# Scratch buffers for the Strassen weight sums in the FFN down projection, and the release points of the raw weight quarters

A Trainium2 kernel in raw Bass, reviewed for correctness before it was run.

## The reference

~~~python
import math
import jax, jax.numpy as jnp
from jax import lax
import numpy as np
D_MODEL = 1024
BATCH = 1
SEQ = 512
DEPTH = 2
DEC_BATCH = 8
DEC_SEQ = 1
PAST_LEN = 4096
PAGE_SIZE = 128
N_MIXERS = 2
N_ML = (DEPTH + 1) // 2
N_GD = DEPTH // 2
N_MEM = 256
D_FF = 2816
FFN_RES = 0.5
EPS = 1e-6
ML_HEADS = 4
ML_DV = D_MODEL // ML_HEADS
ML_DQK = ML_DV // 2
ML_CHUNK = 64
ML_PROJ = 2 * ML_HEADS * ML_DQK + 2 * D_MODEL + 2 * ML_HEADS
GD_HEADS = 8
GD_DK = 128
GD_DV = D_MODEL // GD_HEADS
GD_CONV = 4
GD_CHUNK = 64
GD_QKV = 2 * GD_HEADS * GD_DK + GD_HEADS * GD_DV
GD_PROJ = GD_QKV + GD_HEADS * GD_DV + 2 * GD_HEADS
XA_HEADS = 4
XA_DH = D_MODEL // XA_HEADS
kernel_name = 'hybrid_mlstm_gdn_macaron_memory_step'
def rms_norm(x, g):
    xf = x.astype(jnp.float32)
    y = xf * lax.rsqrt(jnp.mean(xf * xf, axis=-1, keepdims=True) + EPS)
    return (y * g.astype(jnp.float32)).astype(x.dtype)
def head_rms(x, g):
    y = x * lax.rsqrt(jnp.mean(x * x, axis=-1, keepdims=True) + EPS)
    return y * g.astype(jnp.float32)
def l2_normalize(x):
    return x * lax.rsqrt(jnp.sum(x * x, axis=-1, keepdims=True) + EPS)
def swiglu(h, w_gate, w_up, w_down):
    return (jax.nn.silu(h @ w_gate) * (h @ w_up)) @ w_down
def pad_time(a, pad, value):
    if pad == 0:
        return a
    widths = [(0, 0)] * a.ndim
    widths[1] = (0, pad)
    return jnp.pad(a, widths, constant_values=value)
def chunk_layout(length, chunk):
    c = min(chunk, length)
    n_chunks = -(-length // c)
    return c, n_chunks, n_chunks * c - length
def to_chunks(a, n_chunks, c):
    b = a.shape[0]
    return jnp.moveaxis(a.reshape((b, n_chunks, c) + a.shape[2:]), 1, 0)
def from_chunks(a, length):
    n_chunks, b, c = a.shape[:3]
    return jnp.moveaxis(a, 0, 1).reshape((b, n_chunks * c) + a.shape[3:])[:, :length]
def mlstm_chunked(q, k, v, i_pre, log_f, C0, n0, m0):
    length = q.shape[1]
    c, n_chunks, pad = chunk_layout(length, ML_CHUNK)
    xs = (pad_time(q, pad, 0.0), pad_time(k, pad, 0.0), pad_time(v, pad, 0.0),
          pad_time(i_pre, pad, -jnp.inf), pad_time(log_f, pad, 0.0))
    xs = tuple(to_chunks(a, n_chunks, c) for a in xs)
    incl = jnp.tril(jnp.ones((c, c), dtype=bool))
    def step(carry, inp):
        C, nv, m = carry
        qc, kc, vc, ic, fc = [jnp.moveaxis(a, 2, 1) for a in inp]
        b = jnp.cumsum(fc, axis=-1)
        a_inter = b + m[..., None]
        dmat = jnp.where(incl, b[..., :, None] - b[..., None, :] + ic[..., None, :], -jnp.inf)
        m_t = jnp.maximum(a_inter, jnp.max(dmat, axis=-1))
        w_inter = jnp.exp(a_inter - m_t)
        s_qk = jnp.einsum('bhtd,bhsd->bhts', qc, kc) * jnp.exp(dmat - m_t[..., None])
        num = w_inter[..., None] * jnp.einsum('bhtd,bhde->bhte', qc, C) + jnp.einsum('bhts,bhse->bhte', s_qk, vc)
        den = w_inter * jnp.einsum('bhtd,bhd->bht', qc, nv) + jnp.sum(s_qk, axis=-1)
        h = num / jnp.maximum(jnp.abs(den), jnp.exp(-m_t))[..., None]
        m_new = m_t[..., -1]
        w_k = jnp.exp(b[..., -1:] - b + ic - m_new[..., None])
        carry_decay = jnp.exp(b[..., -1] + m - m_new)
        C_new = carry_decay[..., None, None] * C + jnp.einsum('bhs,bhsd,bhse->bhde', w_k, kc, vc)
        n_new = carry_decay[..., None] * nv + jnp.einsum('bhs,bhsd->bhd', w_k, kc)
        return (C_new, n_new, m_new), jnp.moveaxis(h, 1, 2)
    (C, nv, m), hs = lax.scan(step, (C0, n0, m0), xs)
    return from_chunks(hs, length), C, nv, m
def gdn_chunked(q, k, v, beta, log_g, S0):
    length = q.shape[1]
    c, n_chunks, pad = chunk_layout(length, GD_CHUNK)
    xs = tuple(to_chunks(pad_time(a, pad, 0.0), n_chunks, c) for a in (q, k, v, beta, log_g))
    incl = jnp.tril(jnp.ones((c, c), dtype=bool))
    strict = jnp.tril(jnp.ones((c, c), dtype=bool), -1)
    eye = jnp.eye(c, dtype=jnp.float32)
    def step(S, inp):
        qc, kc, vc, bc, gc = [jnp.moveaxis(a, 2, 1) for a in inp]
        gam = jnp.cumsum(gc, axis=-1)
        decay = jnp.exp(jnp.where(incl, gam[..., :, None] - gam[..., None, :], -jnp.inf))
        kk = jnp.einsum('bhtd,bhsd->bhts', kc, kc)
        a_mat = jnp.where(strict, bc[..., :, None] * kk * decay, 0.0) + eye
        u = lax.linalg.triangular_solve(a_mat, bc[..., None] * vc, left_side=True, lower=True, unit_diagonal=True)
        w = lax.linalg.triangular_solve(a_mat, (bc * jnp.exp(gam))[..., None] * kc,
                                        left_side=True, lower=True, unit_diagonal=True)
        u = u - jnp.einsum('bhtd,bhde->bhte', w, S)
        qk = jnp.einsum('bhtd,bhsd->bhts', qc, kc) * decay
        o = jnp.einsum('bhtd,bhde->bhte', qc * jnp.exp(gam)[..., None], S) + jnp.einsum('bhts,bhse->bhte', qk, u)
        g_last = gam[..., -1]
        k_dec = kc * jnp.exp(g_last[..., None] - gam)[..., None]
        S_new = jnp.exp(g_last)[..., None, None] * S + jnp.einsum('bhsd,bhse->bhde', k_dec, u)
        return S_new, jnp.moveaxis(o, 1, 2)
    S, os_ = lax.scan(step, S0, xs)
    return from_chunks(os_, length), S
def mlstm_mixer(h, w_in, b_i, b_f, g_head, w_out, C0, n0, m0):
    bsz, length, _ = h.shape
    f32 = jnp.float32
    hq = ML_HEADS * ML_DQK
    p = h @ w_in
    q, k, v, o, ig, fg = jnp.split(
        p, [hq, 2 * hq, 2 * hq + D_MODEL, 2 * hq + 2 * D_MODEL, 2 * hq + 2 * D_MODEL + ML_HEADS], axis=-1)
    q = q.astype(f32).reshape(bsz, length, ML_HEADS, ML_DQK)
    k = k.astype(f32).reshape(bsz, length, ML_HEADS, ML_DQK) * ML_DQK ** -0.5
    v = v.astype(f32).reshape(bsz, length, ML_HEADS, ML_DV)
    i_pre = ig.astype(f32) + b_i.astype(f32)
    log_f = jax.nn.log_sigmoid(fg.astype(f32) + b_f.astype(f32))
    hh, C, n, m = mlstm_chunked(q, k, v, i_pre, log_f, C0.astype(f32), n0.astype(f32), m0.astype(f32))
    hh = head_rms(hh, g_head.reshape(ML_HEADS, ML_DV)).reshape(bsz, length, D_MODEL)
    out = (hh * jax.nn.sigmoid(o.astype(f32))).astype(h.dtype)
    return out @ w_out, C, n, m
def gdn_mixer(h, conv_prev, w_in, conv_w, a_log, dt_bias, g_out, w_out, S0):
    bsz, length, _ = h.shape
    f32 = jnp.float32
    p = h @ w_in
    qkv, z, b_pre, a_pre = jnp.split(p, [GD_QKV, GD_QKV + D_MODEL, GD_QKV + D_MODEL + GD_HEADS], axis=-1)
    ext = jnp.concatenate([conv_prev.astype(qkv.dtype), qkv], axis=1)
    conv = ext[:, 0:length] * conv_w[0]
    for j in range(1, GD_CONV):
        conv = conv + ext[:, j:j + length] * conv_w[j]
    conv = jax.nn.silu(conv).astype(f32)
    new_conv = ext[:, length:]
    q, k, v = jnp.split(conv, [GD_HEADS * GD_DK, 2 * GD_HEADS * GD_DK], axis=-1)
    q = l2_normalize(q.reshape(bsz, length, GD_HEADS, GD_DK)) * GD_DK ** -0.5
    k = l2_normalize(k.reshape(bsz, length, GD_HEADS, GD_DK))
    v = v.reshape(bsz, length, GD_HEADS, GD_DV)
    beta = jax.nn.sigmoid(b_pre.astype(f32))
    log_g = -jnp.exp(a_log.astype(f32)) * jax.nn.softplus(a_pre.astype(f32) + dt_bias.astype(f32))
    o, S = gdn_chunked(q, k, v, beta, log_g, S0.astype(f32))
    o = head_rms(o, g_out) * jax.nn.silu(z.astype(f32).reshape(bsz, length, GD_HEADS, GD_DV))
    return o.reshape(bsz, length, D_MODEL).astype(h.dtype) @ w_out, S, new_conv
def mem_kv(mem, g_mem, w_k, w_v):
    bsz = mem.shape[0]
    m = rms_norm(mem, g_mem)
    k = (m @ w_k).reshape(bsz, N_MEM, XA_HEADS, XA_DH)
    v = (m @ w_v).reshape(bsz, N_MEM, XA_HEADS, XA_DH)
    return k, v
def cross_attend(h, k, v, w_q, w_o):
    bsz, length, _ = h.shape
    q = (h @ w_q).reshape(bsz, length, XA_HEADS, XA_DH)
    s = jnp.einsum('blhd,bmhd->bhlm', q, k.astype(q.dtype)).astype(jnp.float32) * XA_DH ** -0.5
    p = jax.nn.softmax(s, axis=-1).astype(h.dtype)
    o = jnp.einsum('bhlm,bmhd->blhd', p, v.astype(h.dtype)).reshape(bsz, length, D_MODEL)
    return o @ w_o
def _trunk(x, mem_k, mem_v, ml_C, ml_n, ml_m, gd_S, gd_conv, P):
    new_C, new_n, new_m, new_S, new_conv = [], [], [], [], []
    for layer in range(DEPTH):
        j = layer // N_MIXERS
        x = x + FFN_RES * swiglu(rms_norm(x, P['g_ffn1'][layer]), P['ffn1_w_gate'][layer],
                                 P['ffn1_w_up'][layer], P['ffn1_w_down'][layer])
        h = rms_norm(x, P['g_mix'][layer])
        if layer % N_MIXERS == 0:
            y, C, n, m = mlstm_mixer(h, P['ml_w_in'][j], P['ml_b_i'][j], P['ml_b_f'][j], P['ml_g_head'][j],
                                     P['ml_w_out'][j], ml_C[j], ml_n[j], ml_m[j])
            new_C.append(C)
            new_n.append(n)
            new_m.append(m)
        else:
            y, S, cv = gdn_mixer(h, gd_conv[j], P['gd_w_in'][j], P['gd_conv_w'][j], P['gd_a_log'][j],
                                 P['gd_dt_bias'][j], P['gd_g_out'][j], P['gd_w_out'][j], gd_S[j])
            new_S.append(S)
            new_conv.append(cv)
        x = x + y
        x = x + cross_attend(rms_norm(x, P['g_xattn'][layer]), mem_k[layer], mem_v[layer],
                             P['xa_w_q'][layer], P['xa_w_o'][layer])
        x = x + FFN_RES * swiglu(rms_norm(x, P['g_ffn2'][layer]), P['ffn2_w_gate'][layer],
                                 P['ffn2_w_up'][layer], P['ffn2_w_down'][layer])
    y = rms_norm(x, P['g_final'])
    return y, jnp.stack(new_C), jnp.stack(new_n), jnp.stack(new_m), jnp.stack(new_S), jnp.stack(new_conv)
def setup_inputs(seed: int = 0) -> dict:
    key = jax.random.key(seed)
    ks = iter(jax.random.split(key, 48))
    def nrm(shape, scale):
        return jax.random.normal(next(ks), shape, jnp.float32) * scale
    def unif(shape, lo, hi):
        return jax.random.uniform(next(ks), shape, jnp.float32, lo, hi)
    def gain(shape):
        return 1.0 + nrm(shape, 0.02)
    D = D_MODEL
    s_d = D ** -0.5
    s_ff = D_FF ** -0.5
    dt = jnp.exp(unif((N_GD, GD_HEADS), math.log(1e-3), math.log(1e-1)))
    return {
        'x_prompt': nrm((BATCH, SEQ, D), 1.0),
        'x_sample': nrm((DEC_BATCH, DEC_SEQ, D), 1.0),
        'mem_prompt': nrm((BATCH, N_MEM, D), 1.0),
        'cache_mem_k': nrm((DEPTH, DEC_BATCH, N_MEM, XA_HEADS, XA_DH), 1.0),
        'cache_mem_v': nrm((DEPTH, DEC_BATCH, N_MEM, XA_HEADS, XA_DH), 1.0),
        'state_mlstm_C': nrm((N_ML, DEC_BATCH, ML_HEADS, ML_DQK, ML_DV), 0.1),
        'state_mlstm_n': nrm((N_ML, DEC_BATCH, ML_HEADS, ML_DQK), 0.1),
        'state_mlstm_m': nrm((N_ML, DEC_BATCH, ML_HEADS), 1.0),
        'state_gdn_S': nrm((N_GD, DEC_BATCH, GD_HEADS, GD_DK, GD_DV), 0.1),
        'state_gdn_conv': nrm((N_GD, DEC_BATCH, GD_CONV - 1, GD_QKV), 1.0),
        'g_ffn1': gain((DEPTH, D)),
        'ffn1_w_gate': nrm((DEPTH, D, D_FF), s_d),
        'ffn1_w_up': nrm((DEPTH, D, D_FF), s_d),
        'ffn1_w_down': nrm((DEPTH, D_FF, D), s_ff),
        'g_mix': gain((DEPTH, D)),
        'ml_w_in': nrm((N_ML, D, ML_PROJ), s_d),
        'ml_b_i': -2.0 + nrm((N_ML, ML_HEADS), 0.1),
        'ml_b_f': unif((N_ML, ML_HEADS), 3.0, 6.0),
        'ml_g_head': gain((N_ML, ML_HEADS * ML_DV)),
        'ml_w_out': nrm((N_ML, D, D), s_d),
        'gd_w_in': nrm((N_GD, D, GD_PROJ), s_d),
        'gd_conv_w': nrm((N_GD, GD_CONV, GD_QKV), GD_CONV ** -0.5),
        'gd_a_log': jnp.log(unif((N_GD, GD_HEADS), 1.0, 16.0)),
        'gd_dt_bias': dt + jnp.log(-jnp.expm1(-dt)),
        'gd_g_out': gain((N_GD, GD_DV)),
        'gd_w_out': nrm((N_GD, D, D), s_d),
        'g_xattn': gain((DEPTH, D)),
        'g_mem': gain((DEPTH, D)),
        'xa_w_q': nrm((DEPTH, D, D), s_d),
        'xa_w_k': nrm((DEPTH, D, D), s_d),
        'xa_w_v': nrm((DEPTH, D, D), s_d),
        'xa_w_o': nrm((DEPTH, D, D), s_d),
        'g_ffn2': gain((DEPTH, D)),
        'ffn2_w_gate': nrm((DEPTH, D, D_FF), s_d),
        'ffn2_w_up': nrm((DEPTH, D, D_FF), s_d),
        'ffn2_w_down': nrm((DEPTH, D_FF, D), s_ff),
        'g_final': gain((D,)),
    }
def reference(x_prompt, x_sample, mem_prompt, cache_mem_k, cache_mem_v, state_mlstm_C, state_mlstm_n,
              state_mlstm_m, state_gdn_S, state_gdn_conv, g_ffn1, ffn1_w_gate, ffn1_w_up, ffn1_w_down, g_mix,
              ml_w_in, ml_b_i, ml_b_f, ml_g_head, ml_w_out, gd_w_in, gd_conv_w, gd_a_log, gd_dt_bias, gd_g_out,
              gd_w_out, g_xattn, g_mem, xa_w_q, xa_w_k, xa_w_v, xa_w_o, g_ffn2, ffn2_w_gate, ffn2_w_up,
              ffn2_w_down, g_final):
    P = {
        'g_ffn1': g_ffn1, 'ffn1_w_gate': ffn1_w_gate, 'ffn1_w_up': ffn1_w_up, 'ffn1_w_down': ffn1_w_down,
        'g_mix': g_mix,
        'ml_w_in': ml_w_in, 'ml_b_i': ml_b_i, 'ml_b_f': ml_b_f, 'ml_g_head': ml_g_head, 'ml_w_out': ml_w_out,
        'gd_w_in': gd_w_in, 'gd_conv_w': gd_conv_w, 'gd_a_log': gd_a_log, 'gd_dt_bias': gd_dt_bias,
        'gd_g_out': gd_g_out, 'gd_w_out': gd_w_out,
        'g_xattn': g_xattn, 'xa_w_q': xa_w_q, 'xa_w_o': xa_w_o,
        'g_ffn2': g_ffn2, 'ffn2_w_gate': ffn2_w_gate, 'ffn2_w_up': ffn2_w_up, 'ffn2_w_down': ffn2_w_down,
        'g_final': g_final,
    }
    f32 = jnp.float32
    mks, mvs = [], []
    for layer in range(DEPTH):
        k, v = mem_kv(mem_prompt, g_mem[layer], xa_w_k[layer], xa_w_v[layer])
        mks.append(k)
        mvs.append(v)
    prompt_mem_k = jnp.stack(mks)
    prompt_mem_v = jnp.stack(mvs)
    zC = jnp.zeros((N_ML, BATCH, ML_HEADS, ML_DQK, ML_DV), f32)
    zn = jnp.zeros((N_ML, BATCH, ML_HEADS, ML_DQK), f32)
    zm = jnp.zeros((N_ML, BATCH, ML_HEADS), f32)
    zS = jnp.zeros((N_GD, BATCH, GD_HEADS, GD_DK, GD_DV), f32)
    zconv = jnp.zeros((N_GD, BATCH, GD_CONV - 1, GD_QKV), x_prompt.dtype)
    y_prompt, p_C, p_n, p_m, p_S, p_conv = _trunk(x_prompt, prompt_mem_k, prompt_mem_v, zC, zn, zm, zS, zconv, P)
    y_sample, s_C, s_n, s_m, s_S, s_conv = _trunk(x_sample, cache_mem_k, cache_mem_v, state_mlstm_C, state_mlstm_n,
                                                  state_mlstm_m, state_gdn_S, state_gdn_conv, P)
    return (y_prompt, y_sample, prompt_mem_k, prompt_mem_v, p_C, p_n, p_m, p_S, p_conv, s_C, s_n, s_m, s_S, s_conv)
_drawn_inputs = setup_inputs
def setup_inputs(seed=0):
    import zlib
    import numpy as np
    out = dict(_drawn_inputs(seed))
    spreads = {}
    factors = {'ml_g_head': 3.755,
     'gd_g_out': 24.777,
     'g_xattn': 8.0,
     'g_mem': 2.82,
     'g_ffn2': 4.733,
     'g_final': 7.184}
    for name, (base, spread) in spreads.items():
        noise = np.random.default_rng([zlib.crc32(name.encode()), seed]).standard_normal(out[name].shape)
        drawn = base * np.exp(spread * noise) if base else spread * noise
        out[name] = __import__('jax').numpy.asarray(drawn.astype(out[name].dtype))
    for name, factor in factors.items():
        out[name] = (out[name] * factor).astype(out[name].dtype)
    return out
~~~

## The kernel before

This version passed the check below.

Parts that the change does not touch are left out, as marked.

~~~python
from contextlib import ExitStack, contextmanager
import concourse.bass as bass
from concourse import mybir
ALU = mybir.AluOpType
ACT = mybir.ActivationFunctionType
AX = mybir.AxisListType
F32 = mybir.dt.float32
F32R = mybir.dt.float32r
BF16 = mybir.dt.bfloat16
P = 128
D = 1024
KC = D // P
LP = 512
NS = 8
T = LP + NS
TH = T // 2
FF = 2816
FC = FF // P
FH = FC // 2
SQ = 5
NTG = 5
TG = T // NTG
NMEM = 256
MT = NMEM // P
XH = 4
XD = D // XH
MLH = 4
MLQ = 512
GH = 8
EPS = 1e-6
TB = LP // P
BIG = 1e30
# ... lines 33 to 61 left out
def program(nc, a, o):
    with ExitStack() as ctx:
        def sb(name, shape, dt=F32):
            return ctx.enter_context(nc.sbuf_tensor(name, shape, dt))
        def sem(name):
            return ctx.enter_context(nc.semaphore(name))
# ... lines 68 to 77 left out
        R = sb("R", [P, T])
# ... lines 79 to 101 left out
        ctx.enter_context(nc.sbuf_tensor("region", [P, room // 4], F32))
        base_far = nc.sbuf_base
        room_far = 2 * ((SQ * TH * 4 + 31) // 32 * 32) + SQ * P * 4
        ctx.enter_context(nc.sbuf_tensor("far", [P, room_far // 4], F32))
        def placed(start, room):
# ... lines 107 to 111 left out
                t = nc.alloc_sbuf_tensor_at(name, shape, dt, offset=at[0])
                at[0] += (n + 31) // 32 * 32
                assert at[0] <= start + room, (name, at[0] - start - room)
                return t
            return put
        NP = FC
        AT_HID, AT_T = 12288, room - 2 * 4 * 4 * TH * 4
        assert AT_HID + FC * T * 4 <= AT_T
        wS = nc.alloc_sbuf_tensor_at("wS", [P, 4, 4, P], F32, offset=base)
        wq7 = nc.alloc_sbuf_tensor_at("wq7", [P, 2, 4, P], F32R, offset=base + 8192)
        hid = nc.alloc_sbuf_tensor_at("hid", [P, FC, T], F32, offset=base + AT_HID)
        hid_lo = nc.alloc_sbuf_tensor_at("hid_lo", [P, FC, T], F32R, offset=base + AT_HID)
        Bf = nc.alloc_sbuf_tensor_at("Bf", [P, KC, T], F32, offset=base + AT_HID + 4 * T * 4)
        Tf = nc.alloc_sbuf_tensor_at("Tf", [P, 4, 4, TH], F32, offset=base + AT_HID + 12 * T * 4)
        T_hi = nc.alloc_sbuf_tensor_at("T_hi", [P, 4, 4, TH], F32R, offset=base + AT_T)
        T_lo = nc.alloc_sbuf_tensor_at("T_lo", [P, 4, 4, TH], F32R, offset=base + AT_T + 4 * 4 * TH * 4)
        w2_hi = nc.alloc_sbuf_tensor_at("w2_hi", [P, KC * P], F32R, offset=base + AT_T + 3 * 4 * TH * 4)
        w2_lo = nc.alloc_sbuf_tensor_at("w2_lo", [P, KC * P], F32R, offset=base + AT_T + 7 * 4 * TH * 4)
        wraw = nc.alloc_sbuf_tensor_at("wraw", [P, 2, 4, 4, P], F32, offset=base_raw)
        wq = nc.alloc_sbuf_tensor_at("wq", [P, 7, 2, 4, P], F32R, offset=base_raw + 16384)
        snap = nc.alloc_sbuf_tensor_at("snap", [P, 2, 3, TH], F32, offset=base_tmp)
        def plain_high():
            at_hi, at_lo = base + AT_T, base + AT_T + 4 * 4 * TH * 4
            at = {10: base, 12: base + 2080, 14: base + 4160, 16: at_hi, 18: at_hi + 2080, 20: at_lo, 11: at_lo + 2080,
                  13: at_hi + 4160, 15: at_hi + 6240, 17: at_lo + 4160, 19: at_lo + 6240, 21: at_hi + 8320}
            return {n: nc.alloc_sbuf_tensor_at(f"hid_hi{n}", [P, T], F32R, offset=p) for n, p in at.items()}
        hid_hi = plain_high()
        def block_set(name, offset, dt=F32R):
            return nc.alloc_sbuf_tensor_at(name, [P, SQ, TH], dt, offset=offset)
        SET = (SQ * TH * 4 + 31) // 32 * 32
        set_hi = {n: block_set(f"set_hi{n}", p) for n, p in
                  {"B11": base + 6240, "B21": base_xg, "T1": base_xg + 2 * SET, "T2": base_xg + 3 * SET, "T3": base_xg + 4 * SET,
                   "B22": base_xg + 5 * SET, "T4": base + AT_T + 4 * 4 * TH * 4 + 8320}.items()}
        sum1, sum2 = block_set("sum1", base_far, F32), block_set("sum2", base_far + SET, F32)
        even, odd, left, right = slice(0, 2 * SQ, 2), slice(1, 2 * SQ, 2), slice(0, TH), slice(TH, T)
        set_f = {"B11": hid[:, even, left], "B21": hid[:, odd, left], "B22": hid[:, odd, right], "T1": sum1[:], "T2": sum2[:],
                 "T3": hid[:, even, right], "T4": hid[:, odd, left]}
        sum1_lo, sum2_lo = block_set("sum1_lo", base_far), block_set("sum2_lo", base_far + SET)
        b21_lo = block_set("b21_lo", base_xg + SET)
        set_lo = {"B11": hid_lo[:, even, left], "B21": b21_lo[:], "B22": hid_lo[:, odd, right], "T1": sum1_lo[:], "T2": sum2_lo[:],
                  "T3": hid_lo[:, even, right], "T4": hid_lo[:, odd, left]}
        S1f = nc.alloc_sbuf_tensor_at("S1f", [P, SQ * P], F32, offset=base_far + 2 * SET)
        ACC = ctx.enter_context(nc.psum_tensor("ACC", [P, 4, 512], F32))
        M = ctx.enter_context(nc.psum_tensor("M", [P, 4, 512], F32))
        w_in = [sem(f"w_in{s}") for s in range(4)]
        w_hi_done = sem("w_hi_done")
        w_split = sem("w_split")
        mm_done = sem("mm_done")
        acc_free = sem("acc_free")
        silu_done = sem("silu_done")
        q_in = [sem(f"q_in{b}") for b in range(2)]
        q_sum = sem("q_sum")
        q_high = sem("q_high")
        q_split = sem("q_split")
        q_mm = sem("q_mm")
        q_snap = sem("q_snap")
        q_post = sem("q_post")
        q_gate = sem("q_gate")
        q_hid = sem("q_hid")
        t_b = sem("t_b")
        t_f = sem("t_f")
        t_hi = sem("t_hi")
        t_ready = sem("t_ready")
        xg_hi_done = sem("xg_hi_done")
        xg_ready = sem("xg_ready")
        sq_done = sem("sq_done")
        ssq_added = sem("ssq_added")
        nrm_tok = sem("nrm_tok")
        nrm_ms = sem("nrm_ms")
        nrm_pow = sem("nrm_pow")
        nrm_bc = sem("nrm_bc")
        act_own = sem("act_own")
        dve_own = sem("dve_own")
        pool_own = sem("pool_own")
        ins_done = sem("ins_done")
        stored = sem("stored")
        cv_acc = sem("cv_acc")
        cv_silu = sem("cv_silu")
        VEC = ["g_ffn1:0", "g_ffn1:1", "g_mix:0", "g_mix:1", "g_xattn:0", "g_xattn:1", "g_mem:0", "g_mem:1",
               "g_ffn2:0", "g_ffn2:1", "g_final", "ml_g_head:0"]
        vec_at = {v: KC * n for n, v in enumerate(VEC)}
        def gcol(name, c):
            return cols[:, vec_at[name] + c:vec_at[name] + c + 1]
# ... lines 195 to 242 left out
        ML_QK, ML_V, ML_O = [phase(name, "proj", 8, KC, by4(cols_src(a["ml_w_in"][0][:, at * P:(at + 8) * P])),
# ... lines 244 to 246 left out
        ML_OUT = out_proj("ml_out", a["ml_w_out"][0], "g_xattn:0", 0)
# ... lines 248 to 257 left out
        GD_K = phase("gd_k", "conv", 8, KC, by4(cols_src(a["gd_w_in"][0][:, 1024:2048])), norm=n_norm[0], n0=8)
        GD_Q = phase("gd_q", "conv", 8, KC, by4(cols_src(a["gd_w_in"][0][:, 0:1024])), n0=0)
        GD_V = phase("gd_v", "conv", 8, KC, by4(cols_src(a["gd_w_in"][0][:, 2048:3072])), n0=16)
        GD_CONV = [GD_K, GD_Q, GD_V]
        CONV = list(range(8, 16)) + list(range(8)) + list(range(16, 24))
        n_norm[0] += 1
        GD_Z = phase("gd_z", "projz", 8, KC, by4(cols_src(a["gd_w_in"][0][:, 3072:4096])), n0=24)
        GD_OUT = out_proj("gd_out", a["gd_w_out"][0], "g_xattn:1", 1)
        XA1 = attn_phases(1)
        FF21 = ffn(2, 1, "g_final")
        N_NORM = n_norm[0]
# ... lines 269 to 273 left out
        XG = 2 * KC * T * 4
# ... lines 275 to 305 left out
        scr_m = nc.dram_tensor("scr_m", (MLH, LP), F32).ap()
# ... lines 307 to 330 left out
        RING = 4
# ... lines 332 to 344 left out
        NT = [put(f"NT{c}", [P, GH, P]) for c in range(TB)]
# ... lines 346 to 359 left out
        W = nc.alloc_sbuf_tensor_at("W", [P, 32, 32], F32, offset=base_tmp)
# ... lines 361 to 364 left out
        scr_n = nc.dram_tensor("scr_n", (TB, GH, 4, 32, 32), F32).ap()
        scr_w = nc.dram_tensor("scr_w", (TB, GH, 4, 32, 32), F32).ap()
        scr_x = nc.dram_tensor("scr_x", (TB, GH, 4, 32, 32), F32).ap()
# ... lines 368 to 723 left out
        WFIRST = ["A11p", "A12p", "A21p", "A22p", "A11s", "A12s", "S1", "S2", "S4", "S3", "A22s"]
        WNEXT = ["A11", "A12", "S1", "S2", "S4", "S3", "A21", "A22"]
        each = lambda first, later: [(0, n) for n in first] + [(p, n) for p in (1, 2, 3) for n in later]
        dn_hw = steps("dn_hw", each(WFIRST, WNEXT))
        dn_lw = steps("dn_lw", each(WFIRST, WNEXT))
        dn_sum = steps("dn_sum", each(["S1", "S3", "S2", "S4"], ["S1", "S3", "S2", "S4"]))
        dn_pe = steps("dn_pe", each([f"w{n}" for n in range(1, 11)], ["u0", "u1", "u2", "u3", "u4", "u5", "u6", "x", "u7"]))
        dn_snap = steps("dn_snap", each(["s1", "s5", "s3"], ["s1", "s5", "s3"]))
        dn_dve = steps("dn_dve", each(["s2", "a", "b"], ["s2", "a", "b"]))
        T_PART = [(1, 0), (1, 1), (1, 2), (2, 0), (1, 3), (2, 1), (1, 4), (2, 2), (2, 3), (2, 4), (3, 0), (3, 1), (3, 2), (3, 3), (3, 4)]
# ... lines 734 to 750 left out
        XA = [XA0, XA1]
# ... lines 752 to 754 left out
        HALF = {1: [(0, 0)], 2: [(0, 1), (1, 0)], 3: [(1, 1)], 4: [(2, 0), (2, 1)], 5: [(3, 0)], 6: [(3, 1), (4, 0)],
# ... lines 756 to 758 left out
        VAL = [[0], [1, 2], [3], [4, 5, 6], [7]]
# ... lines 760 to 787 left out
        SETUP = loads_of_setup()
        NVEC = 9
# ... lines 790 to 897 left out
        class Quads:
            ORDER, FIRST, LAST = "1245637", "125637", "1456372"
            SLOT = {"1": 0, "5": 1, "6": 2, "7": 3, "2": 4, "3": 5}
            PAIRS = {"12": slice(0, 5, 4), "57": slice(1, 4, 2), "63": slice(2, 6, 3)}
            N_MM, N_SPLIT, N_POST = 7 * (NP - 2), 4 * (NP - 2) + 1, 3 * (NP - 2) + 1
# ... lines 903 to 952 left out
            def sp(self, sp, ph, m0=2, m1=NP):
                f = ph.ff
                for m in range(m0, m1):
# ... lines 956 to 960 left out
                    for t in (1, 0):
                        at = 2 * (1 - t)
                        sp.dma_start(wraw[:, m % 2, at:at + 2].rearrange("p i k c -> p (i k) c"),
                                     ph.tile(m, t)).then_inc(q_in[m % 2], 16)
# ... lines 965 to 1326 left out
                dve.tensor_tensor(y, y, self.scale(u, 0), ALU.mult).then_inc(q_hid if u % 2 else q_gate, 1)
            def dve(self, dve, own, ph, first=False):
                f = ph.ff
                self.dve_plain(dve, own, ph, first)
                for u in range(2, NP - 1):
                    if u > 2:
                        self.c22(dve, f, u - 1)
                        self.low(dve, ph, u, "63")
                        self.low(dve, ph, u, "57")
                        self.half2(dve, f, u - 1)
                    self.total(dve, f, u + 1, "57")
                    if u > 2:
                        self.c21(dve, f, u - 1)
                    self.low(dve, ph, u + 1, "12" if u < NP - 2 else "1")
                    self.total(dve, f, u + 1, "6")
                    self.low(dve, ph, u + 1, "4")
                    self.total(dve, f, u + 1, "3")
                    if 0 <= u - 4 < len(T_PART):
                        DN.sum_t(dve, ph, *T_PART[u - 4])
                    self.c1(dve, f, u)
                    self.full1(dve, f, u)
                u = NP - 1
                self.c22(dve, f, u - 1)
                self.low(dve, ph, u, "63")
                self.low(dve, ph, u, "57")
                self.half2(dve, f, u - 1)
                self.c21(dve, f, u - 1)
                self.low(dve, ph, u, "2")
                for n in (10, 12, 14):
                    DN.plain_low(dve, f, n)
                DN.low(dve, f, 0, "A11p")
                self.c12(dve, f, u)
                self.c22(dve, f, u)
                for n in (16, 18):
                    DN.plain_low(dve, f, n)
                self.c11(dve, f, u)
                self.full1(dve, f, u)
                self.half2(dve, f, u)
                self.c21(dve, f, u)
        Q = Quads()
        class Down:
            QUARTER = {"A11": 0, "A12": 1, "S2": 0, "S4": 1, "S3": 2, "A21": 2, "A22": 3}
            FIRST = {"A11p": 0, "A12p": 6, "A21p": 12, "A22p": 0, "A11s": 6, "A12s": 12, "S1": 17, "S2": 0, "S4": 6, "S3": 12,
                     "A22s": 17}
            NEXT = {"A11": 0, "A12": FH, "S1": 0, "S2": SQ, "S4": FH, "S3": FH + SQ, "A21": 0, "A22": FH}
            def bank(self, p, n):
                return (ACC if p % 2 == 0 else M)[:, "YZVX".index(n), 0:TH]
            def banks(self, p, t):
                return (ACC if p % 2 == 0 else M)[:, 2 * t:2 * t + 2, 0:TH]
            def partial(self, p, n):
                return self.bank(1 if p == 0 else p, n)
            def extent(self, p, name):
                if p > 0 and name in ("A11", "A12", "A22"):
                    return 0, FH
                if name == "A21" or name[-1] == "p":
                    return SQ, FH
                return 0, SQ
            def source(self, p, name):
                if name == "S1":
                    return S1f[:]
                a, b = self.extent(p, name)
                return raw[:, self.QUARTER[name.rstrip("ps")], a * P:b * P]
            def weights(self, w, p, name):
                a, b = self.extent(p, name)
                k = (self.FIRST if p == 0 else self.NEXT)[name]
                return w[:].rearrange("p s c -> p (s c)")[:, k * P:(k + b - a) * P]
            def sp_room(self, sp, f, p, j):
                n = ["S4", "S4", "S3", "A22s"][j] if p == 1 else ["S2", "S4", "A21", "A22"][j]
                dn_lw.wait(sp, p - 1, n, r=f)
            def sp(self, sp, ph):
                f = ph.ff
                for p in range(4):
                    for j in range(4):
                        if p == 0:
                            Q.sp_room(sp, f, j)
                        else:
                            self.sp_room(sp, f, p, j)
                        sp.dma_start(raw[:, j, 0:FH * P].rearrange("p (k c) -> p k c", c=P), ph.src(p, j)).then_inc(dn_in[j], 16)
            def three(self, pe, out, p, name, k, hi, lo, begin=False):
                c = slice(k * P, k * P + P)
                wh, wl = self.weights(w_hi, p, name)[:, c], self.weights(w_lo, p, name)[:, c]
                pe.matmul(out, wh, hi, start=begin, stop=False, skip_group_check=True)
                pe.matmul(out, wh, lo, start=False, stop=False, skip_group_check=True)
                return pe.matmul(out, wl, hi, start=False, stop=True, skip_group_check=True)
            def tile(self, pe, p, n, name, t, right, begin=False):
                m = slice(TH, T) if right else slice(0, TH)
                k = t // 2 - self.extent(p, name)[0]
                return self.three(pe, self.bank(p, n), p, name, k, hid_hi[t][:, m], hid_lo[:, t, m], begin)
            def tiles(self, pe, p, n, name, odd, right, begin=False):
                for t in range(2 * SQ + odd, FC, 2):
                    mm = self.tile(pe, p, n, name, t, right, begin and t == 2 * SQ)
                return mm
            def product(self, pe, f, p, out, name, b, begin=False):
                if p == 0:
                    dn_hl.wait(pe, b, r=f)
                for k in range(SQ):
                    mm = self.three(pe, out, p, name, k, set_hi[b][:, k], set_lo[b][:, k], begin and k == 0)
                return mm
            def pe_first(self, pe, f):
                weights = lambda n: dn_lw.wait(pe, 0, n, r=f)
                tile_low = lambda t: dn_hl.wait(pe, "p", t, r=f)
                X, V = self.partial(0, "X"), self.partial(0, "V")
                weights("A11p")
                pe.wait_ge(q_post, Q.post(f, NP - 2, "21"))
                for name in ("A11p", "A12p"):
                    odd = name == "A12p"
                    if odd:
                        weights("A12p")
                    for t in range(2 * SQ + odd, FC - 2, 2):
                        tile_low(t)
                        for right in range(2):
                            self.tile(pe, 0, "YZ"[right], name, t, right, t == 2 * SQ)
                for name, t in (("A11p", FC - 2), ("A12p", FC - 1)):
                    tile_low(t)
                    for right in range(2):
                        mm = self.tile(pe, 0, "YZ"[right], name, t, right)
# ... lines 1443 to 1453 left out
                dn_pe.done(self.product(pe, f, 0, self.bank(0, "Y"), "A12s", "B21"), 0, "w5")
                weights("S1")
                dn_pe.done(self.product(pe, f, 0, V, "S1", "T1", True), 0, "w6")
                weights("S2")
                dn_snap.wait(pe, 0, "s1", r=f)
                dn_pe.done(self.product(pe, f, 0, X, "S2", "T2"), 0, "w7")
                weights("S4")
                dn_pe.done(self.product(pe, f, 0, self.bank(0, "Z"), "S4", "B22"), 0, "w8")
                weights("S3")
                dn_dve.wait(pe, 0, "s2", r=f)
                dn_pe.done(self.product(pe, f, 0, X, "S3", "T3"), 0, "w9")
                weights("A22s")
                dn_pe.done(self.product(pe, f, 0, self.bank(0, "V"), "A22s", "T4"), 0, "w10")
            def pe_next(self, pe, f, p):
                weights = lambda n: dn_lw.wait(pe, p, n, r=f)
                snap = lambda n, q=p: dn_snap.wait(pe, q, n, r=f)
                Y, Z, V, X = [self.bank(p, n) for n in "YZVX"]
                weights("A11")
                if p >= 2:
                    dn_dve.wait(pe, p - 2, "b", r=f)
                self.tiles(pe, p, "Y", "A11", 0, 0, True)
                self.tiles(pe, p, "Z", "A11", 0, 1, True)
                if p == 1:
                    dn_dve.wait(pe, 0, "b", r=f)
                dn_pe.done(self.product(pe, f, p, X, "A11", "B11", True), p, "u0")
                weights("A12")
                self.tiles(pe, p, "Y", "A12", 1, 0)
                self.tiles(pe, p, "Z", "A12", 1, 1)
                dn_pe.done(self.product(pe, f, p, Y, "A12", "B21"), p, "u1")
                weights("S1")
                dn_pe.done(self.product(pe, f, p, V, "S1", "T1", True), p, "u2")
                weights("S2")
                snap("s1")
                dn_pe.done(self.product(pe, f, p, X, "S2", "T2"), p, "u3")
                weights("S4")
                dn_pe.done(self.product(pe, f, p, Z, "S4", "B22"), p, "u4")
                weights("S3")
                dn_dve.wait(pe, p, "s2", r=f)
                dn_pe.done(self.product(pe, f, p, X, "S3", "T3"), p, "u5")
                weights("A21")
                snap("s5")
                self.tiles(pe, p, "V", "A21", 0, 0, True)
                snap("s3")
                dn_pe.done(self.tiles(pe, p, "X", "A21", 0, 1), p, "u6")
                weights("A22")
                dn_pe.done(self.tiles(pe, p, "X", "A22", 1, 1), p, "x")
                self.tiles(pe, p, "V", "A22", 1, 0)
                dn_pe.done(self.product(pe, f, p, V, "A22", "T4"), p, "u7")
            def pe(self, pe, ph):
                self.pe_first(pe, ph.ff)
# ... lines 1504 to 1518 left out
            def set_high(self, act, f, b):
# ... lines 1520 to 1524 left out
                elif b[0] == "T":
                    dn_t.wait(act, int(b[1]), SQ - 1, r=f)
                dn_hh.done(act.activation(set_hi[b][:], set_f[b], ACT.Copy), b)
            def set_low(self, dve, f, b):
# ... lines 1529 to 1534 left out
            def high(self, act, f, p, name):
                if name[0] == "A":
                    act.wait_ge(dn_in[self.QUARTER[name.rstrip("ps")]], 16 * (4 * f + p + 1))
                else:
                    dn_sum.wait(act, p, name, r=f)
                if p == 0 and name[-1] == "p" and name != "A22p":
                    act.wait_ge(q_mm, Q.made(f, NP - 1, "7" if name == "A21p" else "6"))
                elif p == 0:
                    dn_pe.wait(act, 0, {"A22p": "w1", "A11s": "w1", "A12s": "w2", "S1": "w2", "S2": "w3", "S4": "w4", "S3": "w5",
                                        "A22s": "w6"}[name], r=f)
                elif name in ("A11", "A12"):
                    dn_pe.wait(act, p - 1, ("w8" if p == 1 else "u6") if name == "A11" else "w10" if p == 1 else "u7", r=f)
                else:
                    dn_pe.wait(act, p, {"S1": "u0", "S2": "u0", "S4": "u1", "S3": "u1", "A21": "u3", "A22": "u5"}[name], r=f)
                dn_hw.done(act.activation(self.weights(w_hi, p, name), self.source(p, name), ACT.Copy), p, name)
            def low(self, dve, f, p, name):
                dn_hw.wait(dve, p, name, r=f)
                if p == 0 and name in ("A12p", "A21p"):
                    dve.wait_ge(q_mm, Q.made(f, NP - 1, "3" if name == "A12p" else "4"))
                dn_lw.done(dve.tensor_tensor(self.weights(w_lo, p, name), self.source(p, name),
                                             self.weights(w_hi, p, name).bitcast(F32), ALU.subtract), p, name)
            def keep_part(self, act, f, p, name):
# ... lines 1557 to 1577 left out
            def act_first(self, act, f):
# ... lines 1579 to 1586 left out
                self.high(act, f, 0, "A12s")
                self.high(act, f, 0, "S1")
                self.set_high(act, f, "T4")
                self.set_high(act, f, "T2")
                self.high(act, f, 0, "S2")
                self.keep_part(act, f, 0, "s1")
                self.set_high(act, f, "B22")
                self.high(act, f, 0, "S4")
                self.high(act, f, 0, "S3")
                self.keep_part(act, f, 0, "s5")
                self.set_high(act, f, "T3")
                self.high(act, f, 0, "A22s")
            def act(self, act, ph):
                f = ph.ff
                self.act_first(act, f)
                self.high(act, f, 1, "A11")
                self.keep_part(act, f, 0, "s3")
                self.square(act, ph, 0)
                for p in (1, 2, 3):
                    self.high(act, f, p, "A12")
                    self.square(act, ph, 2 * p - 1)
                    self.keep_part(act, f, p, "s1")
                    self.high(act, f, p, "S1")
                    self.high(act, f, p, "S2")
                    self.high(act, f, p, "S4")
                    self.high(act, f, p, "S3")
                    self.keep_part(act, f, p, "s5")
                    self.high(act, f, p, "A21")
                    self.keep_part(act, f, p, "s3")
                    self.high(act, f, p, "A22")
                    if p < 3:
                        self.square(act, ph, 2 * p)
                        self.high(act, f, p + 1, "A11")
                for c in range(6):
                    act_gain(act, c, ph.gain)
# ... lines 1622 to 1648 left out
                dn_dve.done(dve.scalar_tensor_tensor(x[:, c, :], y, 0.5, x[:, c, :], ALU.mult, ALU.add), p, "ab"[t])
            def half(self, dve, own, p, right):
                m = slice(TH, T) if right else slice(0, TH)
                y, c = tmp[:, 2, m], 2 * p + 1
                own.link(dve.tensor_tensor(y, self.bank(p, "X" if right else "V"), y, ALU.add))
                own.link(dve.tensor_tensor(y, y, R[:, m], ALU.mult))
                return dve.scalar_tensor_tensor(x[:, c, m], y, 0.5, x[:, c, m], ALU.mult, ALU.add)
            def dve_first(self, dve, f):
                self.low(dve, f, 0, "A12p")
                for n in (11, 13, 15, 17, 19, 20, 21):
                    self.plain_low(dve, f, n)
                self.low(dve, f, 0, "A21p")
                self.set_low(dve, f, "B11")
                self.sum_s(dve, f, 0, "S1")
                self.low(dve, f, 0, "A22p")
                self.low(dve, f, 0, "A11s")
                self.sum_s(dve, f, 0, "S3")
                self.set_low(dve, f, "B21")
                self.low(dve, f, 0, "A12s")
                self.sum_t4(dve, f)
                self.set_low(dve, f, "T1")
                self.low(dve, f, 0, "S1")
                self.sum_s(dve, f, 0, "S2")
                self.set_low(dve, f, "T2")
                self.low(dve, f, 0, "S2")
                self.sum_s(dve, f, 0, "S4")
                self.set_low(dve, f, "B22")
                self.low(dve, f, 0, "S4")
                self.low(dve, f, 0, "S3")
                self.step_two(dve, f, 0)
                self.set_low(dve, f, "T3")
                self.low(dve, f, 0, "A22s")
                self.set_low(dve, f, "T4")
            def dve(self, dve, own, ph):
                f = ph.ff
                self.dve_first(dve, f)
                self.low(dve, f, 1, "A11")
                self.post(dve, own, ph, 0, 0)
                for p in (1, 2, 3):
                    self.post(dve, own, ph, p - 1, 1)
                    self.low(dve, f, p, "A12")
                    for n in ("S1", "S3", "S2"):
                        self.sum_s(dve, f, p, n)
                    self.low(dve, f, p, "S1")
                    self.sum_s(dve, f, p, "S4")
                    for n in ("S2", "S4", "S3"):
                        self.low(dve, f, p, n)
                    self.step_two(dve, f, p)
                    self.low(dve, f, p, "A21")
                    self.post(dve, own, ph, p, 0)
                    self.low(dve, f, p, "A22")
                    if p < 3:
                        self.low(dve, f, p + 1, "A11")
                gains = ph.gain != "g_final"
                for c in range(7 if gains else 0):
                    dve_chunk(dve, c, ph.res, ph.gain)
                if ph.next:
                    self.next_low(dve, ph, 0)
                dn_snap.wait(dve, 3, "s3", r=f)
                dn_pe.wait(dve, 3, "x", r=f)
                self.half(dve, own, 3, True)
                dn_pe.wait(dve, 3, "u7", r=f)
                dn_dve.done(self.half(dve, own, 3, False), 3, "b")
                if ph.next:
                    self.next_low(dve, ph, 1)
                if gains:
                    dve_chunk(dve, 7, ph.res, ph.gain)
            def sum_t(self, dve, ph, t, k):
                f = ph.ff
                b11, b12, b22 = hid[:, 2 * k, left], hid[:, 2 * k, right], hid[:, 2 * k + 1, right]
                if k == 0:
                    dve.wait_ge(acc_free, ph.t0 + 4)
                else:
                    dve.wait_ge(q_hid, Q.gated(f, 2 * k))
                    dve.wait_ge(q_post, Q.post(f, 2 * k + 1, "21"))
                if t == 1:
                    ins = dve.tensor_tensor(sum1[:, k], b12, b11, ALU.subtract)
                elif t == 2:
                    dn_t.wait(dve, 1, k, r=f)
                    ins = dve.tensor_tensor(sum2[:, k], b22, sum1[:, k], ALU.subtract)
                else:
                    dn_t.wait(dve, 2, k, r=f)
                    ins = dve.tensor_tensor(b12, b22, b12, ALU.subtract)
                dn_t.done(ins, t, k)
            def sum_t4(self, dve, f):
                b21 = hid[:, odd, left]
                dn_t.wait(dve, 2, SQ - 1, r=f)
                dn_hl.wait(dve, "B21", r=f)
                dn_t.done(dve.tensor_tensor(b21, b21, sum2[:], ALU.subtract), "T4")
            def sum_s(self, dve, f, p, name):
                r = 4 * f + p
                at = lambda n: raw[:, self.QUARTER[n], 0:SQ * P]
                if name == "S1":
                    dve.wait_ge(dn_in[2], 16 * (r + 1))
                    dve.wait_ge(dn_in[3], 16 * (r + 1))
                    ins = dve.tensor_tensor(S1f[:], at("A21"), at("A22"), ALU.add)
                elif name == "S3":
                    dve.wait_ge(dn_in[0], 16 * (r + 1))
                    ins = dve.tensor_tensor(at("S3"), at("A11"), at("S3"), ALU.subtract)
                elif name == "S2":
                    dn_sum.wait(dve, p, "S3", r=f)
                    ins = dve.tensor_tensor(at("S2"), at("A22"), at("S3"), ALU.subtract)
                else:
                    dve.wait_ge(dn_in[1], 16 * (r + 1))
                    dn_sum.wait(dve, p, "S2", r=f)
                    ins = dve.tensor_tensor(at("S4"), at("A12"), at("S2"), ALU.subtract)
                dn_sum.done(ins, p, name)
        DN = Down()
        rm = keep[:, 392:394]
        macc = keep[:, 390:392]
        sc = keep[:, 0:64]
        P32 = keep[0:32, 64:320]
        def cached(n):
            return k01[n] if n < 2 else cache[:, (n - 2) % RING]
        def cache_src(l, n):
            return a["cache_mem_k" if n < NS else "cache_mem_v"][l, n % NS].rearrange("(m p) h d -> p m (h d)", p=P)
        def pool_first_keys(pool, l, phs):
            pool.wait_ge(mm_done, phs[0].u0)
            for n in range(2):
                pool.dma_start(k01[n][:], cache_src(l, n)).then_inc(k_first[n], 16)
        def pool_cache(pool, l, phs):
            for n in range(2, 2 * NS):
                if n < 2 + RING:
                    pool.wait_ge(mm_done, phs[1].u0 + n - 2)
                elif n < NS + RING:
                    at_dve.wait(pool, "sc", n - RING, r=l)
                else:
                    at_pe.wait(pool, "pv", n - NS - RING, r=l)
                pool.dma_start(cached(n), cache_src(l, n)).then_inc(c_in[(n - 2) % RING], 16)
        def cache_wait(eng, l, n):
            if n < 2:
                eng.wait_ge(k_first[n], 16 * (l + 1))
                return
            s = (n - 2) % RING
            eng.wait_ge(c_in[s], 16 * (l * (4 if s < 2 else 3) + (n - 2) // RING + 1))
        def sp_mem(sp, l, phs):
            if l >= 0:
                sp.wait_ge(mm_done, phs[0].u0)
            sp.dma_start(memN[:], a["mem_prompt"][0].rearrange("(m p) d -> p m d", p=P)).then_inc(at_in, 16)
        def sp_kv_out(sp, l):
            at_act.wait(sp, "kvN", 1, r=l)
            sp.dma_start(o["mem_k"][l].rearrange("(m p) d -> p m d", p=P), kN[:]).then_inc(k_out, 16)
            at_act.wait(sp, "vst", r=l)
            sp.dma_start(o["mem_v"][l].rearrange("(m p) d -> p m d", p=P), vN[:]).then_inc(v_out, 16)
        def act_mem(act, own, l, ready):
            def squares():
                ready()
# ... lines 1796 to 1877 left out
        SCALE = float(XD) ** -0.5
# ... lines 1879 to 2113 left out
        ML_UPD = [2, 0, 3, 1]
# ... lines 2115 to 2142 left out
        class MLstm:
# ... lines 2144 to 2147 left out
            SB = keep[:, 64:164].rearrange("p (h x) -> p h x", h=MLH)
# ... lines 2149 to 2719 left out
        MLX = MLstm()
        G2 = range(2)
        UPDATES = list(range(GH))
# ... lines 2723 to 2773 left out
        class Gdn:
# ... lines 2775 to 2779 left out
            SB = keep[:, 400:560].rearrange("p (h x) -> p h x", h=GH)
# ... lines 2781 to 2787 left out
            U = keep[:, 824:888].rearrange("p (h b) -> p h b", b=NS)
# ... lines 2789 to 2791 left out
            HIGH = [2, 0, 3, 1]
# ... lines 2793 to 2964 left out
            def pe(self, pe):
                A = lambda g: ACC[:, 2 * g, :]
                B = lambda g: ACC[:, 2 * g + 1, :]
                C = lambda g: M[:, 2 * g, :]
                E = lambda g: M[:, 2 * g + 1, :]
# ... lines 2970 to 3473 left out
            def dve(self, dve, own):
# ... lines 3475 to 3477 left out
                C = lambda g: self.four(M[:, 2 * g, :])
                E = lambda g: self.four(M[:, 2 * g + 1, :])
# ... lines 3480 to 3498 left out
                def state(c):
                    for g in G2:
                        gd_pe.wait(dve, "ds", c, g)
                        gd_pe.wait(dve, "o", c, g)
                        A = ACC[:, 2 * g, :] if c < TB - 1 else M[:, 2 + g, :]
# ... lines 3504 to 3640 left out
        GDX = Gdn()
# ... lines 3642 to 3647 left out
        NRES = n_res[0] - 1
# ... lines 3649 to 3911 left out
_INS = ['x_prompt', 'x_sample', 'mem_prompt', 'cache_mem_k', 'cache_mem_v', 'state_mlstm_C', 'state_mlstm_n',
# ... lines 3913 to 3916 left out
_OUTS = [("y_prompt", (LP, D), (1, LP, D)), ("y_sample", (NS, D), (NS, 1, D)),
# ... lines 3918 to 3923 left out
def kernel(**inputs):
# ... lines 3925 to 3931 left out
    for name in _INS:
        v = _np.ascontiguousarray(inputs[name])
        arrays[f"in_{name}"] = v
        a[name] = nc.dram_tensor(f"in_{name}", v.shape, _mybir.dt.from_np(v.dtype), kind="ExternalInput").ap()
    for name, shape, _ in _OUTS:
        o[name] = nc.dram_tensor(f"out_{name}", shape, F32, kind="ExternalOutput").ap()
# ... lines 3938 to 3941 left out
~~~

## The change

The down projection forms four weight sums, S1 to S4, for each of four output passes. S2 used to overwrite raw quarter 0, so that quarter could be reloaded only after S2's last reader. The change puts S1 and S2 one after the other in a single side buffer, `Sf`. The SP engine can then start the next pass's A11 load as soon as S3 has been formed, and the arithmetic stays the same.

~~~diff
--- before.py
+++ after.py
@@ -149,9 +149,9 @@
         sum1_lo, sum2_lo = block_set("sum1_lo", base_far), block_set("sum2_lo", base_far + SET)
         b21_lo = block_set("b21_lo", base_xg + SET)
         set_lo = {"B11": hid_lo[:, even, left], "B21": b21_lo[:], "B22": hid_lo[:, odd, right], "T1": sum1_lo[:], "T2": sum2_lo[:],
                   "T3": hid_lo[:, even, right], "T4": hid_lo[:, odd, left]}
-        S1f = nc.alloc_sbuf_tensor_at("S1f", [P, SQ * P], F32, offset=base_far + 2 * SET)
+        Sf = nc.alloc_sbuf_tensor_at("Sf", [P, SQ * P], F32, offset=base_far + 2 * SET)
         ACC = ctx.enter_context(nc.psum_tensor("ACC", [P, 4, 512], F32))
         M = ctx.enter_context(nc.psum_tensor("M", [P, 4, 512], F32))
         w_in = [sem(f"w_in{s}") for s in range(4)]
         w_hi_done = sem("w_hi_done")
@@ -1364,9 +1364,9 @@
                 self.half2(dve, f, u)
                 self.c21(dve, f, u)
         Q = Quads()
         class Down:
-            QUARTER = {"A11": 0, "A12": 1, "S2": 0, "S4": 1, "S3": 2, "A21": 2, "A22": 3}
+            QUARTER = {"A11": 0, "A12": 1, "S4": 1, "S3": 2, "A21": 2, "A22": 3}
             FIRST = {"A11p": 0, "A12p": 6, "A21p": 12, "A22p": 0, "A11s": 6, "A12s": 12, "S1": 17, "S2": 0, "S4": 6, "S3": 12,
                      "A22s": 17}
             NEXT = {"A11": 0, "A12": FH, "S1": 0, "S2": SQ, "S4": FH, "S3": FH + SQ, "A21": 0, "A22": FH}
             def bank(self, p, n):
@@ -1381,19 +1381,22 @@
                 if name == "A21" or name[-1] == "p":
                     return SQ, FH
                 return 0, SQ
             def source(self, p, name):
-                if name == "S1":
-                    return S1f[:]
+                if name in ("S1", "S2"):
+                    return Sf[:]
                 a, b = self.extent(p, name)
                 return raw[:, self.QUARTER[name.rstrip("ps")], a * P:b * P]
             def weights(self, w, p, name):
                 a, b = self.extent(p, name)
                 k = (self.FIRST if p == 0 else self.NEXT)[name]
                 return w[:].rearrange("p s c -> p (s c)")[:, k * P:(k + b - a) * P]
             def sp_room(self, sp, f, p, j):
-                n = ["S4", "S4", "S3", "A22s"][j] if p == 1 else ["S2", "S4", "A21", "A22"][j]
-                dn_lw.wait(sp, p - 1, n, r=f)
+                if j == 0:
+                    dn_sum.wait(sp, p - 1, "S3", r=f)
+                else:
+                    n = ["S4", "S3" if p == 1 else "A21", "A22s" if p == 1 else "A22"][j - 1]
+                    dn_lw.wait(sp, p - 1, n, r=f)
             def sp(self, sp, ph):
                 f = ph.ff
                 for p in range(4):
                     for j in range(4):
@@ -1686,11 +1689,12 @@
                 self.post(dve, own, ph, 0, 0)
                 for p in (1, 2, 3):
                     self.post(dve, own, ph, p - 1, 1)
                     self.low(dve, f, p, "A12")
-                    for n in ("S1", "S3", "S2"):
-                        self.sum_s(dve, f, p, n)
+                    self.sum_s(dve, f, p, "S1")
+                    self.sum_s(dve, f, p, "S3")
                     self.low(dve, f, p, "S1")
+                    self.sum_s(dve, f, p, "S2")
                     self.sum_s(dve, f, p, "S4")
                     for n in ("S2", "S4", "S3"):
                         self.low(dve, f, p, n)
                     self.step_two(dve, f, p)
@@ -1740,19 +1744,22 @@
                 at = lambda n: raw[:, self.QUARTER[n], 0:SQ * P]
                 if name == "S1":
                     dve.wait_ge(dn_in[2], 16 * (r + 1))
                     dve.wait_ge(dn_in[3], 16 * (r + 1))
-                    ins = dve.tensor_tensor(S1f[:], at("A21"), at("A22"), ALU.add)
+                    if p > 0:
+                        dn_lw.wait(dve, p - 1, "S2", r=f)
+                    ins = dve.tensor_tensor(Sf[:], at("A21"), at("A22"), ALU.add)
                 elif name == "S3":
                     dve.wait_ge(dn_in[0], 16 * (r + 1))
                     ins = dve.tensor_tensor(at("S3"), at("A11"), at("S3"), ALU.subtract)
                 elif name == "S2":
                     dn_sum.wait(dve, p, "S3", r=f)
-                    ins = dve.tensor_tensor(at("S2"), at("A22"), at("S3"), ALU.subtract)
+                    dn_lw.wait(dve, p, "S1", r=f)
+                    ins = dve.tensor_tensor(Sf[:], at("A22"), at("S3"), ALU.subtract)
                 else:
                     dve.wait_ge(dn_in[1], 16 * (r + 1))
                     dn_sum.wait(dve, p, "S2", r=f)
-                    ins = dve.tensor_tensor(at("S4"), at("A12"), at("S2"), ALU.subtract)
+                    ins = dve.tensor_tensor(at("S4"), at("A12"), Sf[:], ALU.subtract)
                 dn_sum.done(ins, p, name)
         DN = Down()
         rm = keep[:, 392:394]
         macc = keep[:, 390:392]
~~~

## The check

The check is the build for the chip, then a run in the instruction-level simulator with its race detector on. The run must end, and the outputs must be finite and agree with the reference within bounds. The ways it can end:

A. it passes
B. a data race: two accesses to the same memory (SBUF, PSUM or DRAM) that nothing orders, a PSUM bank conflict among them
C. a semaphore race: a wait that different increments can meet, or an increment or clear that is not ordered with a wait and can change what the wait sees
D. deadlock or hang: instructions wait on each other for ever, whether the build finds the cycle, the simulator stops, or the run times out
E. NaN or inf turns up in an output or on the way
F. wrong values: finite, but they differ from the reference by more than the check allows
G. a read of memory that was never written or still holds another tile's data, or an access out of bounds
H. the build refuses the kernel: no space, an operand or instruction that the hardware rules do not allow, or a check of the builder such as low-precision accumulation
I. the chip stops the program with an error

## The review, before the run

**Raw quarter 0, released earlier (highest risk).** SP now reloads it after `dn_sum.wait(sp, p - 1, "S3", r=f)`. The remaining readers of quarter 0 are the ACT high part of A11, the DVE low part of A11 and the S3 sum.
- For p-1 = 1, `self.low(dve, f, 1, "A11")` stands before the loop, and for p-1 = 2, `self.low(dve, f, p + 1, "A11")` closes the previous trip, so in both cases it precedes that pass's `sum_s` S3.
- For p-1 = 0, A11p's low is issued at the end of `Quads.dve`. `self.low(dve, f, 0, "A11s")` stands directly before `self.sum_s(dve, f, 0, "S3")`.
- Each low begins with `dn_hw.wait(dve, p, name, r=f)`, so ACT's read is finished too.
- S2 and S4 no longer touch quarter 0: `source` returns `Sf[:]` for S2, and S4 subtracts `Sf[:]`.
- The old code already relied on a later DVE increment covering earlier DVE reads. `dn_lw` "S2" covered the S4 sum's read of quarter 0.

**`sp_room` indices.** The list `["S4", "S3" if p == 1 else "A21", "A22s" if p == 1 else "A22"][j - 1]` gives j=1 S4, j=2 S3/A21 and j=3 A22s/A22. These equal the old entries for j=1..3.

**`dn_in[0]` counts.** The load for pass p raises the semaphore to 16·(4f+p+1). It is issued only after the S3 sum of p-1, which itself waited for 16·(4f+p). ACT's A11 waits for that pass have also been met, so no pending wait can be satisfied by the wrong load.

**`Sf`, S1 to S2 in one pass.** S1's readers are ACT high and DVE low. The S2 write waits `dn_lw.wait(dve, p, "S1", r=f)`, and low S1 itself waited on `dn_hw`. In `dve_first`, low S1 already preceded the S2 sum. In the later passes the reordered loop now does the same.

**`Sf`, S2 to the next S1.** The readers are ACT high, DVE low and the S4 sum.
- The new wait names `dn_lw` (p-1, "S2"). In pass 0 low S2 comes before the S4 sum, so this wait alone does not cover that read.
- It is covered elsewhere. Low S4 of pass 0 waits `dn_hw` S4, which ACT posts after `dn_sum` S4. DVE order covers it as well.
- In later passes the S4 sum precedes low S2.
- Between successive FFNs, DVE order and the `dn_hw` chain cover pass 3.

**Read after write.** The Trainium skill ("VectorE: DVE Perf Modes") says that consecutive DVE instructions do not by themselves make a read after write safe. S4's read of `Sf` follows `dn_sum.wait(dve, p, "S2", r=f)`. S2's read of S3 follows the `dn_sum` S3 wait. Low S2 reads `Sf` behind `dn_hw`, and ACT posts that only after the `dn_sum` S2 wait.

**Step order.** `dn_sum` lists S1, S3, S2, S4, and DVE still issues them in that order. The `dn_lw` order is unchanged.

**Deadlock.** Low S1 now precedes the S2 sum. It needs ACT's high S1, which needs `dn_sum` S1 and PE "u0". "u0" needs A11's weights and an earlier `dn_dve` "b", both issued earlier on DVE. On ACT, A12, the square and snapshot s1 come before high S1, and none of them needs S2. The new waits on DVE name its own earlier instructions.

**Sizes and values.** `Sf` has 640 fp32 per partition, the shape and place of the old `S1f`. S4 remains A12 − S2, and S2 remains A22 − S3. No path reads `Sf` before its first write. `QUARTER["S2"]` has no remaining use in the shown code.

**Least trusted place.** `Sf` now lives until low S2 of pass 3, where the old buffer ended at low S1. Code left out could reuse the far region. PE's "u3" reads the neighbouring `sum2_lo` in that region and itself needs `dn_lw` S2, so a release point that protects the whole region covers `Sf`.

Chances: A 93%, B 3%, C 0.5%, D 1%, E 0.3%, F 1%, G 0.4%, H 0.6%, I 0.2%.

Forecast: A.

## The result

The version passed the check. It also gave the right result on a Trainium2 chip.

## An earlier try

An earlier version of this change failed with a data race:

~~~text
RaceCondition: Single-core race (core 0)
WRITE(Sf_87) without proper synchronization with prior op READ(Sf_87) which is DVE instruction #325, but this WRITE is only synchronized with DVE instructions through #321.
Prior Instruction I-22338 : DVE TensorTensor wait:S[dn_hw]>=7 out=[dt.float32r@w_lo_set+2176:[[2816, 128], [1, 640]]] in=[dt.float32@Sf_87_set:[[640, 128], [1, 640]], dt.float32@w_hi_set+2176:[[2816, 128], [1, 640]]] op=AluOpType.subtract  update:S[dn_lw]++1
Current Instruction I-22340 : DVE TensorTensor wait:S[dn_sum]>=2 out=[dt.float32@Sf_87_set:[[640, 128], [1, 640]]] in=[dt.float32@raw_set+4224:[[5632, 128], [1, 640]], dt.float32@raw_set+2816:[[5632, 128], [1, 640]]] op=AluOpType.subtract  update:S[dn_sum]++1
~~~

From that version to this one:

~~~diff
--- before.py
+++ after.py
@@ -1739,24 +1739,27 @@
                 dn_t.wait(dve, 2, SQ - 1, r=f)
                 dn_hl.wait(dve, "B21", r=f)
                 dn_t.done(dve.tensor_tensor(b21, b21, sum2[:], ALU.subtract), "T4")
             def sum_s(self, dve, f, p, name):
                 r = 4 * f + p
                 at = lambda n: raw[:, self.QUARTER[n], 0:SQ * P]
                 if name == "S1":
                     dve.wait_ge(dn_in[2], 16 * (r + 1))
                     dve.wait_ge(dn_in[3], 16 * (r + 1))
+                    if p > 0:
+                        dn_lw.wait(dve, p - 1, "S2", r=f)
                     ins = dve.tensor_tensor(Sf[:], at("A21"), at("A22"), ALU.add)
                 elif name == "S3":
                     dve.wait_ge(dn_in[0], 16 * (r + 1))
                     ins = dve.tensor_tensor(at("S3"), at("A11"), at("S3"), ALU.subtract)
                 elif name == "S2":
                     dn_sum.wait(dve, p, "S3", r=f)
+                    dn_lw.wait(dve, p, "S1", r=f)
                     ins = dve.tensor_tensor(Sf[:], at("A22"), at("S3"), ALU.subtract)
                 else:
                     dve.wait_ge(dn_in[1], 16 * (r + 1))
                     dn_sum.wait(dve, p, "S2", r=f)
                     ins = dve.tensor_tensor(at("S4"), at("A12"), Sf[:], ALU.subtract)
                 dn_sum.done(ins, p, name)
         DN = Down()
         rm = keep[:, 392:394]
         macc = keep[:, 390:392]
~~~

## Why

**S2 over S1 in `Sf`: the earlier try decides.** S1 and S2 now share one buffer, so the S2 sum must wait until every reader of S1 has finished. There are two readers, ACT's high part and DVE's low part.
- ACT is covered: low S1 opens with `dn_hw.wait(dve, p, name, r=f)`.
- The low part's own read is covered only by `dn_lw.wait(dve, p, "S1", r=f)`.

The earlier try lacked that line and was refused. Its prior instruction waits `S[dn_hw]>=7`, and S1 is seventh in `WFIRST`. It writes `w_lo` at element 2176 = 17·128, the place `FIRST` gives S1. The refused write waits `S[dn_sum]>=2` (S1, then S3) and reads raw quarters 3 and 2, so it is the S2 sum of pass 0. Both run on DVE in the right issue order, and the detector did not accept that as order.

Its numbers fit `dve_first`. The read is #325. Counting back one instruction per helper, `set_low` T1 is #324, `sum_t4` #323, low A12s #322 and `set_low` B21 #321. `sum_t4` waits `dn_hl.wait(dve, "B21", r=f)`, which would give "through #321". This count assumes one counted instruction per helper, and part of `set_low` is left out.

**The loop had to be reordered.** The old loop formed S2 before `self.low(dve, f, p, "S1")`. In one shared buffer that order would give low S1 the values of S2 (not run); the diff from the earlier try shows no loop change, so that try already had the new order. With the new wait and the old order, the S2 sum (waiter) would then stand on DVE ahead of low S1 (holder of the increment), and DVE would stop for ever (not run). The new loop puts low S1 first, as `dve_first` already did.

**The next S1 over S2.** The added wait is `dn_lw.wait(dve, p - 1, "S2", r=f)`. By the code shown, a longer chain already orders this:
- low A12 of pass p precedes the S1 sum and waits for `dn_hw` A12.
- ACT's high A12 waits for "w10" (p = 1) or "u7" of pass p-1.
- PE posts those after `weights("A22s")` or `weights("A22")`, and both lows come after low S2 on DVE.

So this wait looks redundant. A version without it alone was not run, and the earlier error does not name it.

In pass 0, low S2 precedes the S4 sum, so `dn_lw` S2 does not cover S4's read of `Sf`. Low S4 does: it waits for `dn_hw` S4, which ACT posts after `dn_sum` S4. From pass 3 to the next FFN, DVE waits `dn_pe.wait(dve, 3, "u7", r=f)`, which PE posts after `weights("A22")`.

**Raw quarter 0.** SP refills it after `dn_sum` S3 of p-1. The readers of A11 come before that sum on DVE, and each low waits for ACT's high. For SP, S3's increment stands for all earlier DVE work, and the passing run accepts this. It is safe only because S2 no longer lives there: `source` returns `Sf[:]`, and S4 subtracts `Sf[:]`. If S4 still read quarter 0, the refill could overlap that read (not run).

**Values.** S2 is still A22 − S3 and S4 still A12 − S2; only the place of S2 moved.

**Not settled.** Other uses of the far region lie partly in lines left out; the pass is the evidence there.

## On a chip

The final version also gave the right result on a Trainium2 chip, as the result states, but that run shows only the timings it met. Whether the earlier try's unguarded overwrite would go wrong on the chip is open: the skill page on the Vector engine measures a same-engine read after write without a semaphore, not a write after a read.

## The review in hindsight

The forecast was right. The deciding step was "The S2 write waits `dn_lw.wait(dve, p, "S1", r=f)`, and low S1 itself waited on `dn_hw`", which closes both readers of S1; the earlier try failed for want of exactly that wait.

There is one real flaw. "DVE order covers it as well" and "DVE order and the `dn_hw` chain cover pass 3" count issue order on DVE as protection for a later DVE write. The earlier try shows the detector refusing that. The conclusions stand because the semaphore chain that the review gives beside each holds: `dn_hw` S4 for the S4 sum's read, and for pass 3 the `dn_hw` chain, which "u7" backs up.

The review saw that the `dn_lw` S2 wait does not cover S4's read in pass 0. It did not notice that low A12's chain through "w10" or "u7" already orders the S1 write.

## What to carry to other kernels

When two values that had separate buffers are made to share one, list every reader of the first, including readers on the engine that will overwrite it. Require a semaphore wait, direct or through another engine, for each, or, for a reader on the overwriting engine, a wait or an explicit drain: the detector refused a DVE write after a DVE read that had only issue order. When such a wait names an earlier step of the same engine, check on every path that the step is issued before the wait.
